# A change to a kernel

A Trainium2 kernel in raw Bass. Each change is traced through the code before it is run; then its result is given, and at the end why.

## The inputs

From the reference program:

~~~python
D_MODEL = 1024
BATCH = 1
SEQ = 1024
DEPTH = 1
N_ATTN_HEADS = 8
ATTN_HEAD_DIM = 64
N_KV_GROUPS = 2
Q_LORA_RANK = 256
N_IDX_HEADS = 8
IDX_HEAD_DIM = 64
TOPK_MAX = 256
Q_BLOCK = 128
N_BUCKETS = 32
MAX_DISTANCE = 128
N_REC_HEADS = 4
REC_HEAD_DIM = 128
CHUNK = 64
FFN_HIDDEN = -(-8 * D_MODEL // (3 * 256)) * 256
ATTN_WIDTH = N_ATTN_HEADS * ATTN_HEAD_DIM
KV_WIDTH = N_KV_GROUPS * ATTN_HEAD_DIM
IDX_Q_WIDTH = N_IDX_HEADS * IDX_HEAD_DIM
REC_WIDTH = N_REC_HEADS * REC_HEAD_DIM
IN_SPLITS = [Q_LORA_RANK, KV_WIDTH, KV_WIDTH, IDX_HEAD_DIM, N_IDX_HEADS,
             REC_WIDTH, REC_WIDTH, REC_WIDTH, REC_WIDTH, 2 * D_MODEL]
IN_WIDTH = sum(IN_SPLITS)
IN_POINTS = [int(p) for p in np.cumsum(IN_SPLITS)[:-1]]
EPS = 1e-6
kernel_name = "hybrid_dsa_hgrn2_gated_block"
_drawn_inputs = setup_inputs
def setup_inputs(seed: int = 0) -> dict:
    key = jax.random.key(seed)
    ks = jax.random.split(key, 20)
    f32 = jnp.float32
    def w(k, shape, fan_in):
        return jax.random.normal(k, shape, f32) * (fan_in ** -0.5)
    def gain(k, shape):
        return 1.0 + 0.02 * jax.random.normal(k, shape, f32)
    return {
        "x": jax.random.normal(ks[0], (BATCH, SEQ, D_MODEL), f32),
        "c": jax.random.normal(ks[1], (BATCH, D_MODEL), f32),
        "w_ada": w(ks[2], (DEPTH, D_MODEL, 6 * D_MODEL), D_MODEL),
        "b_ada": 0.02 * jax.random.normal(ks[3], (DEPTH, 6 * D_MODEL), f32),
        "norm1_w": gain(ks[4], (DEPTH, D_MODEL)),
        "w_in": w(ks[5], (DEPTH, D_MODEL, IN_WIDTH), D_MODEL),
        "q_norm_w": gain(ks[6], (DEPTH, Q_LORA_RANK)),
        "w_uq": w(ks[7], (DEPTH, Q_LORA_RANK, ATTN_WIDTH), Q_LORA_RANK),
        "w_uq_idx": w(ks[8], (DEPTH, Q_LORA_RANK, IDX_Q_WIDTH), Q_LORA_RANK),
        "rel_bias": 0.5 * jax.random.normal(ks[9], (N_BUCKETS, N_ATTN_HEADS), f32),
        "lb_logits": 0.5 * jax.random.normal(ks[10], (DEPTH + 1, REC_WIDTH), f32),
        "rec_norm_w": gain(ks[11], (DEPTH, REC_HEAD_DIM)),
        "w_branch_attn": w(ks[12], (DEPTH, ATTN_WIDTH, D_MODEL), ATTN_WIDTH),
        "w_branch_rec": w(ks[13], (DEPTH, REC_WIDTH, D_MODEL), REC_WIDTH),
        "w_out": w(ks[14], (DEPTH, D_MODEL, D_MODEL), D_MODEL),
        "norm2_w": gain(ks[15], (DEPTH, D_MODEL)),
        "w_ffn_gate": w(ks[16], (DEPTH, D_MODEL, FFN_HIDDEN), D_MODEL),
        "w_ffn_up": w(ks[17], (DEPTH, D_MODEL, FFN_HIDDEN), D_MODEL),
        "w_ffn_down": w(ks[18], (DEPTH, FFN_HIDDEN, D_MODEL), FFN_HIDDEN),
        "final_norm_w": gain(ks[19], (D_MODEL,)),
    }
def setup_inputs(seed=0):
    import zlib
    import numpy as np
    out = dict(_drawn_inputs(seed))
    spreads = {}
    factors = {'norm1_w': 5.87,
     'q_norm_w': 8.0,
     'lb_logits': 5.801,
     'rec_norm_w': 8.0,
     'norm2_w': 15.811,
     'final_norm_w': 7.777,
     'rel_bias': 6.254}
    for name, (base, spread) in spreads.items():
        noise = np.random.default_rng([zlib.crc32(name.encode()), seed]).standard_normal(out[name].shape)
        drawn = base * np.exp(spread * noise) if base else spread * noise
        out[name] = __import__('jax').numpy.asarray(drawn.astype(out[name].dtype))
    for name, factor in factors.items():
        out[name] = (out[name] * factor).astype(out[name].dtype)
    return out
~~~

## The kernel

This version passes the check below. Parts that the changes do not touch are left out, as marked.

~~~python
import math
from contextlib import ExitStack
import numpy as np
import concourse.bass as bass
from concourse import mybir
F32 = mybir.dt.float32
F32R = mybir.dt.float32r
I32 = mybir.dt.int32
U8 = mybir.dt.uint8
ALU = mybir.AluOpType
ACT = mybir.ActivationFunctionType
AX = mybir.AxisListType
P = 128
SEQ = 1024
D = 1024
KD = D // P
NT = SEQ // P
HALF = 512
NH = 8
HD = 64
LORA = 256
# ... lines 22 to 29 left out
EPS = 1e-6
C_CQ, C_K, C_V, C_KI, C_WI = 0, 256, 384, 512, 576
C_RQ, C_RF, C_RI, C_RG, C_GATE = 584, 1096, 1608, 2120, 2632
# ... lines 33 to 36 left out
class Ring:
    def __init__(self, slots):
        self.order, self.src, self.dst, self.slot, self.full, self.free = [], {}, {}, {}, {}, {}
        self.fills, self.last = [0] * slots, [(None, None)] * slots
    def add(self, name, slot, src, dst, done, over=None):
        self.order.append(name)
        self.src[name], self.dst[name], self.slot[name] = src, dst, slot
        self.fills[slot] += len(dst) if isinstance(dst, list) else 1
        self.full[name] = 16 * self.fills[slot]
        free = {}
        for s in over or [slot]:
            now, before = self.last[s]
            if now != done:
                now, before = done, now
            self.last[s] = (now, before)
            if before:
                free[before[0].name] = max(before, free.get(before[0].name, before), key=lambda x: x[1])
        self.free[name] = list(free.values())
# ... lines 55 to 58 left out
def build(nc, ctx, T):
    def sb(name, shape, dt=F32):
        return ctx.enter_context(nc.sbuf_tensor(name, shape, dt))
    def sem(name):
        return ctx.enter_context(nc.semaphore(name))
# ... lines 64 to 69 left out
    def at(off, *dims):
        n = 1
        for d in dims:
            n *= d
        ap = arena[:, off:off + n]
        if len(dims) == 2:
            ap = ap.rearrange("p (a b) -> p a b", a=dims[0])
        if len(dims) == 3:
            ap = ap.rearrange("p (a b c) -> p a b c", a=dims[0], b=dims[1])
        return ap
    A0, B0, C0, D0, E0, F0, G0, H0 = 0, 8192, 12288, 16384, 20480, 25088, 29184, 43520
# ... lines 81 to 87 stand in the diff
    kT = [at(D0, SEQ), at(D0 + 1024, SEQ)]
    kiT = at(D0 + 2048, SEQ)
    v_tok = at(D0 + 3072, NT, P)
# ... lines 91 to 93 left out
    cqT = at(G0 + 2048, 2, SEQ)
# ... lines 95 to 98 left out
    sgT = [at(G0 + 1024 * i, SEQ) for i in range(2)]
    rqT = [at(G0 + 2048 + 1024 * i, SEQ) for i in range(2)]
    kkT = at(G0 + 4096, SEQ)
    cumT = at(G0 + 5120, SEQ)
    expT = [at(G0 + 6144 + 1024 * i, SEQ) for i in range(2)]
    zT = [at(G0 + 8192 + 1024 * i, SEQ) for i in range(2)]
    bias_rev = at(G0 + 8192, NH, 256)
# ... lines 106 to 112 stand in the diff
    o_sq = at(G0 + 4096, NT * RW)
    s_buf = [at(G0 + 4096 + 1024 * i, SEQ) for i in range(2)]
    p_buf = [at(G0 + 6144 + 1024 * i, SEQ) for i in range(2)]
# ... lines 116 to 144 left out
    ring_uq = [at(H0 + 1024 * i, 2, 512) for i in range(4)]
# ... lines 146 to 149 left out
    c_wide = sb("c_wide", [P, KD, P])
# ... lines 151 to 157 left out
    ss = sb("ss", [P, 64])
    rstd = sb("rstd", [P, 64])
# ... lines 160 to 163 left out
    lvl_mask = sb("lvl_mask", [P, 8, P], U8)
# ... lines 165 to 179 left out
    bank = [pp[i // 2][:, (i % 2) * 512:(i % 2) * 512 + 512] for i in range(8)]
# ... lines 181 to 195 left out
    mask_loaded = sem("mask_loaded")
# ... lines 197 to 208 left out
    brow_ready = sem("brow_ready")
    pj_full = sem("pj_full")
# ... lines 211 to 224 stand in the diff
    sc_added = sem("sc_added")
    sc_masked = sem("sc_masked")
# ... lines 227 to 241 left out
    ks_read = sem("ks_read")
    ada_loaded = [sem(f"ada_loaded{j}") for j in range(4)]
    part_full = sem("part_full")
    part_ready = sem("part_ready")
# ... lines 246 to 248 left out
    turned_dve = sem("turned_dve")
    h_ready = sem("h_ready")
    hT_hi_ready = sem("hT_hi_ready")
    hT_lo_first = sem("hT_lo_first")
    hT_lo_second = sem("hT_lo_second")
# ... lines 254 to 259 stand in the diff
    cum_ready = sem("cum_ready")
    diff_ready = sem("diff_ready")
# ... lines 262 to 267 left out
    lv_full = sem("lv_full")
    lv_free = sem("lv_free")
# ... lines 270 to 277 stand in the diff
    grow_ready = sem("grow_ready")
    near_ready = sem("near_ready")
# ... lines 280 to 301 left out
    res_full = sem("res_full")
    res_gated = sem("res_gated")
# ... lines 304 to 311 stand in the diff
    h2_hi_ready = sem("h2_hi_ready")
    h2_ready = sem("h2_ready")
# ... lines 314 to 318 left out
    dn_gated = sem("dn_gated")
# ... lines 320 to 336 stand in the diff
    ring = Ring(4)
    ADA_COLS = [0, D, HALF, D + HALF] + [D * part + HALF * j for part in (3, 4, 2, 5) for j in range(2)]
# ... lines 339 to 343 left out
    E = {}
    def plan_split(name, src, dst):
        s = len(ring.order) % 2
        E[name] = len(E)
        ring.add(name, s, src(s), dst(s), (e_lo_ready, len(E)))
    def plan_tile(name, c0):
        plan_split(name, lambda s: wtile(w_in, c0), lambda s: ring_buf[:, s])
# ... lines 351 to 356 left out
    def plan_rf_rq(h):
        plan_tile(("rf", h), C_RF + h * P)
        plan_tile(("rq", h), C_RQ + h * P)
    def plan_gates(q):
        for j in range(4):
            plan_tile(("gate", q, j), C_GATE + (4 * q + j) * P)
# ... lines 363 to 372 stand in the diff
    plan_gates(0)
    plan_rf_rq(2)
    plan_gates(1)
    plan_rf_rq(3)
    plan_gates(2)
    plan_gates(3)
    plan_ada(4, 12)
# ... lines 380 to 386 stand in the diff
    def split_views(name):
        e, s = E[name], ring.slot[name]
        if name[0] == "a":
            cut = lambda ap: ap.rearrange("p (k c) -> p k c", c=512)[:, :, 0:LORA + P + NIH]
# ... lines 391 to 400 left out
    def split_hi(act, n, i=0, per=0):
# ... lines 402 to 404 left out
        act.activation(w_hi[n % 2][:, :], raw[:, n % 4, :], ACT.Copy).then_inc(hi_ready, 1)
# ... lines 406 to 433 left out
    def _(sp):
# ... lines 435 to 445 left out
        sp.dma_start(rb_sb[:, :], T["rel_bias"]).then_inc(rb_loaded, 16)
        sp.dma_start(bk_sb, T["bucket_steps"]).then_inc(rb_loaded, 16)
        for t in range(NT):
            sp.dma_start(x_tok[:, t, :], x_d[t]).then_inc(x_loaded[t], 16)
        sp.dma_start(mask_wide.bitcast(I32), T["level_masks"].rearrange("p (u t) -> p u t", u=8)).then_inc(mask_loaded, 16)
        def load(name):
# ... lines 452 to 454 left out
            for to, of in zip(dst, src) if isinstance(dst, list) else [(dst, src)]:
                sp.dma_start(to, of).then_inc(ring_full[ring.slot[name]], 16)
        def load_from(a, b):
            for name in ring.order[ring.order.index(a):ring.order.index(b)]:
                load(name)
        def ada_columns(j):
            for q in range(4):
# ... lines 462 to 479 stand in the diff
            sp.wait_ge(spilled[i], 16 * 8)
# ... lines 481 to 485 left out
        for r, c0 in enumerate((2 * D, 5 * D)):
            sp.dma_start(gb_rows[:, r, :], T["b_ada"][:, c0:c0 + D].broadcast_to([P, D])).then_inc(gb_loaded, 16)
# ... lines 488 to 544 left out
        for hf in range(2):
# ... lines 546 to 560 left out
    def _(pool):
# ... lines 562 to 571 left out
        def second_rest(k):
            pool.wait_ge(hT_hi_ready, k + 1)
            pool.tensor_tensor(hT_lo[:, k, HALF:SEQ], h_raw[:, k, HALF:SEQ], hT_hi[:, k, HALF:SEQ].bitcast(F32), ALU.subtract).then_inc(hT_lo_second, 1)
        def split_rests(a, b):
            for e in range(E[a], E[b] + 1):
                name = E_NAMES[e]
# ... lines 578 to 598 stand in the diff
            if h:
                pool.wait_ge(ro_full, 2 * h)
            pool.tensor_scalar(kkT, sgT[h % 2], -1.0, 1.0, ALU.mult, ALU.add).then_inc(kk_ready, 1)
# ... lines 602 to 604 left out
        def differences(h, u):
# ... lines 606 to 618 left out
            nb = SEQ // (2 * m)
# ... lines 620 to 626 stand in the diff
        forget(1)
        split_rests(("rg", 2), ("gate", 0, 0))
# ... lines 629 to 672 left out
    def _(act):
        steps = [0]
        def link(ins):
            steps[0] += 1
            ins.then_inc(act_step, 1)
            act.wait_ge(act_step, steps[0])
        def evac(g, out, in_, f=ACT.Copy, **kw):
            act.wait_ge(pj_full, g + 1)
            act.activation(out, in_, f, **kw).then_inc(pj_free, 1)
        hi_done = [0]
        def split_to(last):
            while hi_done[0] <= last:
                e = hi_done[0]
                name = E_NAMES[e]
                raw_tile, hi, _ = split_views(name)
                act.wait_ge(ring_full[ring.slot[name]], ring.full[name])
                if e >= 2:
                    act.wait_ge(*E_USED[e - 2])
                act.activation(hi, raw_tile, ACT.Copy).then_inc(e_hi_ready, 1)
                hi_done[0] += 1
# ... lines 693 to 698 left out
        act.activation(c_act[:, :], vcol[:, V_C:V_C + KD], ACT.Silu).then_inc(cact_ready, 1)
        act.wait_ge(brow_full, 1)
        act.activation(brow[:, :], bank[6][0:NH, 0:384], ACT.Copy).then_inc(brow_ready, 1)
        for half in range(2):
            for t in range(4 * half, 4 * half + 4):
                act.wait_ge(x_loaded[t], 16)
# ... lines 705 to 712 stand in the diff
            act.activation(h_raw[:, k, hf * HALF:(hf + 1) * HALF], bank[2 + g % 4], ACT.Copy).then_inc(turned_act, 1)
        act.wait_ge(lb_ready, 1)
        act.activation(lb_e[:, :], lb_e[:, :], ACT.Exp).then_inc(lbe_ready, 1)
        def part_copy(j):
# ... lines 717 to 732 stand in the diff
        for k in range(4, KD):
            round_h(k)
        for hf in range(2):
            cols = slice(hf * HALF, (hf + 1) * HALF)
            act.wait_ge(pj_full, G_B + hf + 1)
            act.activation(kT[0][0:HD, cols], bank[hf][0:HD, :], ACT.Copy)
            act.activation(kT[1][HD:P, cols], bank[hf][HD:P, :], ACT.Copy).then_inc(pj_free, 1)
        split_to(E[("a", 0)])
        for hf in range(2):
            evac(G_B + 2 + hf, kiT[:, hf * HALF:(hf + 1) * HALF], bank[2 + hf])
        split_to(E[("a", 1)])
        def wait_rows(n, t):
            if t == 7:
                act.wait_ge(rows_used, 4 * (n + 1))
            else:
# ... lines 748 to 753 stand in the diff
            if t >= 3:
                act.wait_ge(cqsq_done, t - 2)
# ... lines 756 to 767 stand in the diff
            spills[0] += 1
            if n >= 2:
                act.wait_ge(spilled[n % 2], 16 * (n // 2))
            if in_ is None:
                evac(g, over[n % 2], bank[g % 2], f)
                act.wait_ge(pj_free, g + 1)
            else:
                act.activation(over[n % 2], in_, f).then_inc(ks_read, 1)
                act.wait_ge(ks_read, g)
# ... lines 777 to 779 left out
        for b in SCORED:
            n = P * (b + 1)
            for h in range(NIH):
                act.wait_ge(sc_full, i + 1)
                if i >= 2:
# ... lines 785 to 790 stand in the diff
        def rfq(h):
            for k, (dst, f) in enumerate(((sgT[h % 2], ACT.Sigmoid), (rqT[h % 2], ACT.Silu))):
                split_ahead((("rf", "rq")[k], h))
                for hf in range(2):
                    g = G_RFQ[h] + 2 * k + hf
                    evac(g, dst[:, hf * HALF:(hf + 1) * HALF], bank[g % 2], f)
        def logf(h):
            act.wait_ge(f_ready, h + 1)
            act.wait_ge(kk_ready, h + 1)
            act.activation(sgT[h % 2], sgT[h % 2], ACT.Ln).then_inc(g_ready, 1)
# ... lines 801 to 816 left out
        def last_keys(h):
            for k in range(2):
                act.wait_ge(kl_full, 2 * h + k + 1)
                act.activation(kl_tok[:, 4 * k:4 * k + 4, :], bank[2 + k].rearrange("p (c t) -> p c t", t=P),
                               ACT.Copy).then_inc(kl_free, 1)
        def rec_out(h):
            for k in range(2):
                act.wait_ge(ro_full, 2 * h + k + 1)
                act.activation(ri_tok[:, 4 * k:4 * k + 4, h * P:(h + 1) * P], bank[2 + k].rearrange("p (c t) -> p c t", t=P),
                               ACT.Copy).then_inc(ro_free, 1)
        gT = gates_d.rearrange("(m p) t -> m p t", p=P)
        def half(x):
# ... lines 829 to 833 left out
            if name[0] == "gate":
                to_dram(g, ACT.Sigmoid, gT[4 * name[1] + name[2], :, cols])
            elif name[0] == "rf":
                evac(g, sgT[name[1] % 2][:, cols], bank[g % 2], ACT.Sigmoid)
# ... lines 838 to 846 stand in the diff
        rfq(1)
        split_to(E[("gate", 0, 0)])
# ... lines 849 to 852 left out
        for h in range(RH):
# ... lines 854 to 860 left out
            for i in range(UNITS):
# ... lines 862 to 865 left out
                for x in half_after(h, i):
                    half(x)
# ... lines 868 to 875 stand in the diff
            act.activation(rec_hi[:, h, k * HALF:(k + 1) * HALF], bank[2 + n % 2], ACT.Copy,
                           scale=vcol[:, V_RN:V_RN + 1]).then_inc(rt_free, 1)
        for j in range(4):
            act.wait_ge(bias_full, j + 1)
            act.activation(bias8[:, 2 * j:2 * j + 2, :], bank[j % 2].rearrange("p (h j) -> p h j", h=2), ACT.Copy).then_inc(bias_ready, 1)
# ... lines 881 to 898 left out
        def attn_out(b):
            act.wait_ge(at_full, b + 1)
            act.activation(attn_hi[:, :, ORDER[b] * P:(ORDER[b] + 1) * P], bank[b % 2].rearrange("p (c t) -> p c t", t=P), ACT.Copy).then_inc(attn_hi_ready, 1)
# ... lines 902 to 912 left out
        def stationary_hi(st, src):
            hi = mix_hi if st < ST_DN else hid_hi
            act.activation(hi[st % 2][:, :], src, ACT.Copy).then_inc(st_hi, 1)
        def square(t):
            act.wait_ge(x1_ready, t + 1)
            if t:
                act.wait_ge(sq4_done, t)
# ... lines 920 to 927 stand in the diff
                for t in range(4):
# ... lines 929 to 936 left out
        for g in range(2 * KD):
# ... lines 938 to 943 left out
            act.activation(h2_hi[:, k, hf * HALF:(hf + 1) * HALF], h2_tmp[g % 2], ACT.Copy).then_inc(h2_hi_ready, 1)
        def two_hidden(i):
            for j in range(2):
                for hf in range(2):
# ... lines 948 to 953 left out
                    act.activation(silu_buf[2 * j + hf], bank[4 * j + hf], ACT.Silu).then_inc(silu_ready, 1)
# ... lines 955 to 967 left out
        def final_sums(hf):
            for t in range(4 * hf, 4 * hf + 4):
                act.wait_ge(x2_ready, t + 1)
# ... lines 971 to 978 stand in the diff
        down_steps(1, range(2))
# ... lines 980 to 986 left out
    def _(pe):
        def use(name):
            pe.wait_ge(ring_full[ring.slot[name]], ring.full[name])
        def product(out, pairs):
            for k, (a, b) in enumerate(pairs):
                last = pe.matmul(out, a, b, start=(k == 0), stop=(k == len(pairs) - 1))
            return last
# ... lines 994 to 1003 left out
        def ada_chunk(j, out):
            for q in range(4):
                use(("ada", j, q))
                for k in range(2):
                    last = pe.matmul(out, c_wide[:, 2 * q + k, :], ring_uq[ring.slot[("ada", j, q)]][:, k, :], start=(q + k == 0), stop=(q == 3 and k == 1))
# ... lines 1009 to 1019 stand in the diff
            for c in range(4):
                last = pe.matmul(bank[7][:, P + 4 * j + c:P + 4 * j + c + 1], part_sb[j % 2][:, c * P:(c + 1) * P], pick[:, :], start=True, stop=True)
            last.then_inc(col_full, 1)
        for g in range(16):
            hf, k = divmod(g, KD)
            pe.wait_ge(xn_ready, 4 * hf + 4)
            if g >= 4:
                pe.wait_ge(turned_dve if g % 2 else turned_act, (g - 4) // 2 + 1)
            turn4(bank[2 + g % 4], [x_tok[:, 4 * hf + t, k * P:(k + 1) * P] for t in range(4)]).then_inc(tr_full, 1)
        pe.wait_ge(cwide_ready, 1)
        pe.wait_ge(vcol_ready, 1)
        pe.wait_ge(pick_ready, 1)
        ada_parts(0)
        ada_cols(0)
        ada_parts(1)
        ada_cols(1)
        def key_part(name, b0, ks):
            e = E[name]
            pe.wait_ge(e_lo_ready, e + 1)
            for k in ks:
                pe.wait_ge(hT_lo_first, k + 1)
                pe.wait_ge(hT_lo_second, k + 1)
                for hf in range(2):
# ... lines 1043 to 1045 left out
                    if k == KD - 1:
                        last.then_inc(pj_full, 1)
# ... lines 1048 to 1058 stand in the diff
            for q in range(4):
                e = E[(name, q)]
# ... lines 1061 to 1068 left out
                    elif q == 3:
                        last.then_inc(ks_full, 1)
# ... lines 1071 to 1081 stand in the diff
            for hf in range(2):
# ... lines 1083 to 1093 stand in the diff
            turn4(bank[2 + n], [cq_tok[:, 4 * hf + t, kk * P:(kk + 1) * P] for t in range(4)]).then_inc(cqt_full, 1)
        use("uqi")
# ... lines 1096 to 1103 stand in the diff
            m, hf = divmod(x, 2)
            g = G_UQ + x
            pe.wait_ge(pj_free, g - 1)
            product(bank[g % 2], [(w_q[:, k, m * P:(m + 1) * P], cqT[:, k, hf * HALF:(hf + 1) * HALF]) for k in range(2)]).then_inc(pj_full, 1)
# ... lines 1108 to 1120 left out
        def rfq(h):
            one_tile(("rf", h), G_RFQ[h])
            one_tile(("rq", h), G_RFQ[h] + 2)
        def half(x):
# ... lines 1125 to 1153 left out
        def rec_first(h):
# ... lines 1155 to 1157 left out
            else:
                pe.wait_ge(sc_relu, len(SCORED) * NIH)
                pe.wait_ge(ks_read, 3 * NT)
# ... lines 1161 to 1169 left out
        def rec_last(h):
            pe.wait_ge(lv_free, LV * h + LV)
            pe.wait_ge(state_ready, h + 1)
            for k in range(2):
                for c in range(4 * k, 4 * k + 4):
                    pairs = [(pT_rec[:, c, :], ri_tok[:, c, h * P:(h + 1) * P])]
                    if c:
# ... lines 1177 to 1183 stand in the diff
        rfq(1)
        pe.wait_ge(pj_free, G_RFQ[1] + 4)
        pe.wait_ge(ks_read, 2 * NT)
# ... lines 1187 to 1316 left out
        def hidden(j, m, hf, i=0):
# ... lines 1318 to 1355 left out
    def _(dve):
        steps = [0]
        def link(ins):
            steps[0] += 1
            ins.then_inc(dve_step, 1)
            dve.wait_ge(dve_step, steps[0])
        link(dve.memset(scan_gate[:, :], 1.0))
        link(dve.memset(scan_gate[:, 0:SEQ:P], 0.0))
        link(dve.memset(pT_rec, 0.0))
        dve.wait_ge(vt_full, 1)
# ... lines 1366 to 1373 stand in the diff
        dve.tensor_tensor(lb_e[:, 0:RH], lb0, lb[:, :], ALU.subtract)
        dve.tensor_tensor(lb_e[:, RH:2 * RH], lb1, lb[:, :], ALU.subtract).then_inc(lb_ready, 1)
        dve.wait_ge(ident_ready, 1)
        dve.tensor_reduce(pick[:, :], ident[:, 0:P:32], AX.X, ALU.add).then_inc(pick_ready, 1)
        def turned(g):
            hf, k = divmod(g, KD)
            dve.wait_ge(tr_full, g + 1)
# ... lines 1381 to 1388 stand in the diff
        for g in range(1, 16, 2):
# ... lines 1390 to 1394 left out
        dve.tensor_scalar(one_lb[:, :], lb[:, :], -1.0, 1.0, ALU.mult, ALU.add).then_inc(lb_ready, 1)
# ... lines 1396 to 1404 left out
        dve.wait_ge(ident_ready, 1)
# ... lines 1406 to 1411 stand in the diff
            dve.wait_ge(turned_act, 8)
            dve.wait_ge(turned_dve, 8)
            dve.wait_ge(col_full, 2 * half + 2)
            link(dve.tensor_tensor(mod[:, four], a[:, 0:4], vcol[:, V_BADA + 4 * half:V_BADA + 4 * half + 4], ALU.add))
            link(dve.tensor_tensor(gain1[:, four], a[:, 4:8], vcol[:, V_BADA + 8 + 4 * half:V_BADA + 12 + 4 * half], ALU.add))
            dve.scalar_tensor_tensor(gain1[:, four], gain1[:, four], 1.0, vcol[:, V_N1 + 4 * half:V_N1 + 4 * half + 4], ALU.add, ALU.mult).then_inc(mod_read, 1)
            dve.wait_ge(mod_read, half + 1)
            for k in range(4 * half, 4 * half + 4):
                dve.tensor_scalar(h_raw[:, k, :], h_raw[:, k, :], gain1[:, k:k + 1], mod[:, k:k + 1], ALU.mult, ALU.add).then_inc(h_ready, 1)
                if k % 4:
# ... lines 1422 to 1429 stand in the diff
            kk, hf = divmod(n, 2)
            dve.wait_ge(cqt_full, n + 1)
            dve.tensor_scalar(cqT[:, kk, hf * HALF:(hf + 1) * HALF], bank[2 + n], vcol[:, V_QN + kk:V_QN + kk + 1], None,
                              ALU.mult).then_inc(cqt_free, 1)
        topk_steps = [0, 0, 0]
        i = 0
        for b in SCORED:
            n = P * (b + 1)
            for h in range(NIH):
# ... lines 1439 to 1441 left out
                else:
                    dve.wait_ge(sc_added, i)
                    ins = dve.scalar_tensor_tensor(W[b], relu_buf[i % 2][:, 0:n], wi[:, b, h:h + 1], W[b], ALU.mult, ALU.add)
                ins.then_inc(sc_added, 1)
                i += 1
        def topk(blocks, first=0, last=TOPK // 8):
# ... lines 1448 to 1463 left out
            for j, b in enumerate(blocks):
                dve.wait_ge(topk_step, topk_steps[j])
                dve.tensor_scalar(W[b], W[b], (PICKED + NONCAUSAL) / 2, MASKED, ALU.is_gt, ALU.mult).then_inc(topk_done, 1)
        def cumulate(h):
# ... lines 1468 to 1470 left out
            dve.tensor_tensor_scan(cumT, scan_gate[:, :], sgT[h % 2], 0.0, ALU.mult, ALU.add).then_inc(cum_ready, 1)
        def weigh(h, u):
# ... lines 1473 to 1475 left out
            e = expT[n % 2]
# ... lines 1477 to 1483 stand in the diff
            if u == 1:
# ... lines 1485 to 1487 left out
                dve.tensor_tensor(z, kkT, e, ALU.mult).then_inc(z_ready, 1)
# ... lines 1489 to 1496 left out
            dve.tensor_tensor(z4[:, :, 1, :], q4[:, :, 1, :], e4[:, :, 1, :], ALU.mult).then_inc(z_ready, 1)
# ... lines 1498 to 1511 left out
        def carry(h):
            for c in range(NT - 1):
                if c % 4 == 0:
                    dve.wait_ge(u_full, 2 * h + c // 4 + 1)
                add = bank[4 + c // 4][:, (c % 4) * P:(c % 4 + 1) * P]
                if c == 0:
                    link(dve.tensor_copy(states[:, 1, :], add))
                else:
                    ins = dve.scalar_tensor_tensor(states[:, c + 1, :], states[:, c, :], decay[:, c:c + 1], add, ALU.mult, ALU.add)
# ... lines 1521 to 1534 left out
        for h in range(RH):
# ... lines 1536 to 1548 left out
            place(h, 7)
# ... lines 1550 to 1557 stand in the diff
        dve.wait_ge(on_ready, 1)
        dve.wait_ge(rg_loaded, 16)
        dve.tensor_tensor(rg_tok, ri_tok, rg_tok, ALU.mult).then_inc(on_ready, 1)
# ... lines 1561 to 1564 left out
        dve.tensor_tensor(g1_row, pp[2][:, :], gb_rows[:, 0, :], ALU.add).then_inc(grow_ready, 1)
        dve.tensor_tensor(g2_row, pp[3][:, :], gb_rows[:, 1, :], ALU.add).then_inc(grow_ready, 1)
        dve.wait_ge(on_ready, 2)
        for n in range(2 * RH):
# ... lines 1569 to 1571 left out
            dve.scalar_tensor_tensor(rec_lo[:, h, cols], bank[2 + n % 2], vcol[:, V_RN:V_RN + 1], rec_hi[:, h, cols].bitcast(F32),
                                     ALU.mult, ALU.subtract).then_inc(rt_lo, 1)
# ... lines 1574 to 1628 left out
        for m in range(KD):
# ... lines 1630 to 1632 left out
            for r in range(2):
                dve.wait_ge(w_used if r else y_full, m + 1)
                ins = dve.tensor_tensor(y_tmp[:, r, :], pp[2 * (m % 2) + r][:, :], gate_in[m % 2][:, r, :], ALU.mult)
            ins.then_inc(y_gated, 1)
            dve.wait_ge(y_gated, m + 1)
            dve.tensor_tensor(mixT[:, m * SEQ:(m + 1) * SEQ], y_tmp[:, 0, :], y_tmp[:, 1, :], ALU.add).then_inc(mix_ready, 1)
# ... lines 1639 to 1643 left out
        def gate_rows(t, full, last_step, tmp, gate, gated, added):
# ... lines 1645 to 1650 left out
            dve.tensor_tensor(tmp[t % 2], pp[t % 4][:, :], gate, ALU.mult).then_inc(gated, 1)
        def gate_res(t):
# ... lines 1653 to 1660 stand in the diff
            for t in range(4 * hf, 4 * hf + 4):
                dve.tensor_scalar(xn2[t], x1[:, t, :], rstd[:, 8 + t:9 + t], None, ALU.mult).then_inc(xn2_ready, 1)
# ... lines 1663 to 1690 left out
        for hf in range(2):
# ... lines 1692 to 1699 left out
        def two_hidden(i):
            for j in range(2):
                split_lo(dve, S_FF + 2 * j + 2, i, 4)
                for hf in range(2):
# ... lines 1704 to 1708 left out
                    dve.tensor_tensor(hidT[:, bass.ds(i * (2 * SEQ) + (j * SEQ + hf * HALF), HALF)], bank[4 * j + 2 + hf], silu_buf[2 * j + hf],
                                      ALU.mult).then_inc(hid_ready, 1)
# ... lines 1711 to 1719 left out
        def gate_down(t):
# ... lines 1721 to 1728 stand in the diff
        down_steps(0, range(2))
# ... lines 1730 to 1778 left out
~~~

## The check

Each version is built for the chip and then run in the instruction-level simulator with its race detector on. The run must end, and the outputs must be finite and agree with the reference within bounds. A version can fail by a data race, a semaphore race, a deadlock, NaN or inf, wrong values, a read of memory that it has not written, or a refusal by the build. The simulator fills memory that was never written with NaN and refuses most reads of bytes that still belong to an earlier tile.

## Change 1, to the kernel above

~~~diff
--- before.py
+++ after.py
@@ -81,7 +81,7 @@
     hT_hi, hT_lo = rounded("hT_hi", A0, KD, SEQ), rounded("hT_lo", B0, KD, SEQ)
     x_tok = at(G0, NT, D)
     h_raw = own("h_raw", B0, KD, SEQ)
-    ada_buf = [at(o, KD, HALF) for o in (D0, F0, G0, G0 + 4096)]
+    ada_buf = [at(o, KD, HALF) for o in (D0, F0, A0 + 4096, G0 + 8192)]
     part_sb = [at(E0 + 3072 + HALF * i, HALF) for i in range(2)]
     qT = at(B0, 4, SEQ)
     qiT = at(F0, 4, SEQ)
@@ -106,7 +106,7 @@
     flip = at(G0 + 10240, P)
     qaT = at(G0 + 10240, SEQ)
     gb_rows = at(G0 + 11264, 2, D)
-    mask_wide = at(G0 + 11264, 8, P)
+    mask_wide = at(G0 + 13312, 8, P)
     kl_tok = at(G0 + 11264, NT, P)
     pT_rec = at(G0 + 12288, NT, P)
     states = at(G0 + 13312, NT, P)
@@ -211,14 +211,12 @@
     pj_free = sem("pj_free")
     tr_full = sem("tr_full")
     xsq_done = sem("xsq_done")
-    std1_done = sem("std1_done")
-    ssum1 = sem("ssum1")
+    root_ready = sem("root_ready")
+    mean_ready = sem("mean_ready")
     xn_ready = sem("xn_ready")
     lbe_ready = sem("lbe_ready")
     lb_ready = sem("lb_ready")
     cqsq_done = sem("cqsq_done")
-    ssum2 = sem("ssum2")
-    std2_done = sem("std2_done")
     cqn_ready = sem("cqn_ready")
     sc_full = sem("sc_full")
     sc_relu = sem("sc_relu")
@@ -254,6 +252,8 @@
     cqt_full = sem("cqt_full")
     cqt_free = sem("cqt_free")
     k_copied = sem("k_copied")
+    qi_full = sem("qi_full")
+    qi_free = sem("qi_free")
     f_ready = sem("f_ready")
     kk_ready = sem("kk_ready")
     g_ready = sem("g_ready")
@@ -270,8 +270,6 @@
     ro_full = sem("ro_full")
     ro_free = sem("ro_free")
     osq_ready = sem("osq_ready")
-    ssum3 = sem("ssum3")
-    std3_done = sem("std3_done")
     on_ready = sem("on_ready")
     rt_full = sem("rt_full")
     rt_free = sem("rt_free")
@@ -304,8 +302,6 @@
     x1_ready = sem("x1_ready")
     x1_stored = [sem(f"x1_stored{i}") for i in range(2)]
     sq4_done = sem("sq4_done")
-    ssum4 = sem("ssum4")
-    std4_done = sem("std4_done")
     xn2_ready = sem("xn2_ready")
     t2_full = sem("t2_full")
     t2_read = sem("t2_read")
@@ -320,17 +316,18 @@
     x2_ready = sem("x2_ready")
     far_done = sem("far_done")
     sq5_done = sem("sq5_done")
-    ssum5 = sem("ssum5")
-    std5_done = sem("std5_done")
     y_ready = sem("y_ready")
     out_stored0 = sem("out_stored0")
     out_stored = sem("out_stored")
     fin_loaded = sem("fin_loaded")
     block = ctx.enter_context(nc.Block())
     G_B = 0
-    G_UQI = G_B + 4
-    G_UQ = G_UQI + 8
-    G_RFQ = [G_UQ + 8, G_UQ + 12, G_UQ + 24, G_UQ + 36]
+    G_RF0 = G_B + 4
+    G_UQ = G_RF0 + 2
+    G_RQ0 = G_UQ + 8
+    G_RFQ = [None, G_RQ0 + 2, G_RQ0 + 14, G_RQ0 + 26]
+    RF_DONE = [G_RF0 + 2] + [g + 2 for g in G_RFQ[1:]]
+    RQ_DONE = [G_RQ0 + 2] + [g + 4 for g in G_RFQ[1:]]
     G_GATE = [g + 4 for g in G_RFQ[1:]]
     G_GATE.append(G_GATE[2] + 8)
     G_END = G_GATE[3] + 8
@@ -363,10 +360,11 @@
     plan_tile("kk", C_K)
     plan_split("ki", lambda s: [wtile(w_in, C_KI, HD)] * 2, lambda s: [ring_buf[:, s, :, 0:HD], ring_buf[:, s, :, HD:P]])
     plan_rows("a", [(C_CQ, 256), (C_V, P), (C_WI, NIH)])
-    for name, done in (("uqi", G_UQI + 8), ("uq", G_UQ + 8)):
+    plan_tile(("rf", 0), C_RF)
+    for name, done in (("uqi", (qi_full, 8)), ("uq", (pj_full, G_UQ + 8))):
         slot = len(ring.order) % 2
-        ring.add(name, slot, T["w_uq_idx" if name == "uqi" else "w_uq"][0].rearrange("(k p) c -> p k c", p=P), ring_uq[slot], (pj_full, done))
-    plan_rf_rq(0)
+        ring.add(name, slot, T["w_uq_idx" if name == "uqi" else "w_uq"][0].rearrange("(k p) c -> p k c", p=P), ring_uq[slot], done)
+    plan_tile(("rq", 0), C_RQ)
     plan_rows("ri", [(C_RI, RW)])
     plan_rf_rq(1)
     plan_rows("rg", [(C_RG, RW)])
@@ -380,7 +378,7 @@
     E_NAMES = list(E)
     E_GROUP = {"kk": G_B, "ki": G_B + 2}
     for h in range(RH):
-        E_GROUP[("rf", h)], E_GROUP[("rq", h)] = G_RFQ[h], G_RFQ[h] + 2
+        E_GROUP[("rf", h)], E_GROUP[("rq", h)] = RF_DONE[h] - 2, RQ_DONE[h] - 2
     for q in range(4):
         E_GROUP.update({("gate", q, j): G_GATE[q] + 2 * j for j in range(4)})
     E_USED = [(pj_full, E_GROUP[n] + 2) if n in E_GROUP else (rows_used, 4 * ("a", "ri", "rg").index(n[0]) + n[1] + 1) for n in E_NAMES]
@@ -462,18 +460,17 @@
                 src = w_ada[2 * q * P:2 * (q + 1) * P, ADA_COLS[j]:ADA_COLS[j] + HALF].rearrange("(k p) c -> p k c", p=P)
                 sp.dma_start(ada_buf[j][:, 2 * q:2 * q + 2, :], src).then_inc(ada_loaded[j], 16)
         ada_columns(0)
+        load_from("kk", ("a", 0))
         ada_columns(1)
-        load_from("kk", ("a", 0))
-        sp.wait_ge(tr_full, 16)
         ada_columns(2)
         ada_columns(3)
         sp.wait_ge(brow_ready, 1)
         sp.dma_start(bias_d, brow[:, :]).then_inc(brow_stored, 16)
-        load_from(("a", 0), "uqi")
+        load_from(("a", 0), ("rf", 0))
         sp.wait_ge(pj_free, G_B + 2)
         sp.dma_start(kT[0][HD:P, :], kT[0][0:HD, :]).then_inc(k_copied, 16)
         sp.dma_start(kT[1][0:HD, :], kT[1][HD:P, :]).then_inc(k_copied, 16)
-        load_from("uqi", ("ada", 4, 0))
+        load_from(("rf", 0), ("ada", 4, 0))
         sp.wait_ge(pj_full, G_END)
         load_from(("ada", 4, 0), ("ada", 5, 0))
         for i in range(2):
@@ -578,21 +575,20 @@
                 raw_tile, hi, lo = split_views(name)
                 pool.wait_ge(e_hi_ready, e + 1)
                 pool.tensor_tensor(lo, raw_tile, hi.bitcast(F32), ALU.subtract).then_inc(e_lo_ready, 1)
-        split_rests("kk", "kk")
-        second_rest(0)
-        second_rest(1)
-        split_rests("ki", "ki")
-        for k in range(2, KD):
+        split_rests("kk", "ki")
+        for k in range(KD):
             second_rest(k)
-        split_rests(("a", 0), ("a", 3))
+        split_rests(("a", 0), ("rf", 0))
         for n, b in enumerate(SCORED):
+            if n == 1:
+                split_rests(("rq", 0), ("rq", 0))
             pool.wait_ge(sc_added, NIH * (n + 1))
             diag = W[b][:, b * P:(b + 1) * P]
             pool.affine_select(out=diag, in_=diag, compare_op=ALU.is_ge, fill=NONCAUSAL, base=0,
                                pattern=[[-1, P]], channel_multiplier=1).then_inc(sc_masked, 1)
         def forget(h):
             pool.wait_ge(lb_ready, 1)
-            pool.wait_ge(pj_free, G_RFQ[h] + 2)
+            pool.wait_ge(pj_free, RF_DONE[h])
             pool.tensor_scalar(sgT[h % 2], sgT[h % 2], one_lb[:, h:h + 1], lb[:, h:h + 1], ALU.mult, ALU.add).then_inc(f_ready, 1)
         def keep(h):
             pool.wait_ge(f_ready, h + 1)
@@ -620,7 +616,6 @@
             ref = a4[:, :, 0, m - 1:m].broadcast_to([P, nb, m])
             pool.tensor_tensor(e4[:, :, 0, :], ref, a4[:, :, 0, :], ALU.subtract)
             pool.tensor_tensor(e4[:, :, 1, :], a4[:, :, 1, :], ref, ALU.subtract).then_inc(diff_ready, 1)
-        split_rests(("rf", 0), ("rq", 0))
         forget(0)
         keep(0)
         split_rests(("ri", 0), ("rg", 1))
@@ -705,8 +700,8 @@
                 if t:
                     act.wait_ge(xsq_done, t)
                 act.activation(sq_junk, x_tok[:, t, :], ACT.Square, accum_out=ss[:, t:t + 1]).then_inc(xsq_done, 1)
-            act.wait_ge(ssum1, half + 1)
-            act.activation(rstd[:, 4 * half:4 * half + 4], ss[:, 8 + 4 * half:12 + 4 * half], ACT.Sqrt).then_inc(std1_done, 1)
+            act.wait_ge(mean_ready, half + 1)
+            act.activation(rstd[:, 4 * half:4 * half + 4], ss[:, 8 + 4 * half:12 + 4 * half], ACT.Sqrt).then_inc(root_ready, 1)
         for g in range(0, 16, 2):
             hf, k = divmod(g, KD)
             act.wait_ge(tr_full, g + 1)
@@ -717,16 +712,14 @@
             act.wait_ge(part_full, j + 1)
             if j >= 2:
                 act.wait_ge(col_full, j - 1)
-            act.activation(part_sb[j % 2], bank[6], ACT.Copy).then_inc(part_ready, 1)
+            act.activation(part_sb[j % 2], bank[6 - j % 2], ACT.Copy).then_inc(part_ready, 1)
         def round_h(k):
             act.wait_ge(h_ready, k + 1)
             act.activation(hT_hi[:, k, :], h_raw[:, k, :], ACT.Copy).then_inc(hT_hi_ready, 1)
         part_copy(0)
+        split_to(E["ki"])
         part_copy(1)
-        split_to(E["kk"])
-        round_h(0)
-        split_to(E["ki"])
-        for k in range(1, 4):
+        for k in range(4):
             round_h(k)
         part_copy(2)
         part_copy(3)
@@ -748,6 +741,8 @@
                 act.wait_ge(ks_full, 7 * n + t + 1)
         split_to(E[("a", 3)])
         for t in range(NT):
+            if t == 4:
+                split_to(E[("rf", 0)])
             wait_rows(0, t)
             ps = bank[t]
             act.activation(sq_junk[:, 256 * (t % 4):256 * (t % 4) + LORA], ps[:, 0:LORA], ACT.Square, accum_out=ss[:, 16 + t:17 + t]).then_inc(cqsq_done, 1)
@@ -756,12 +751,14 @@
             act.activation(cq_tok[:, t, :], ps[:, 0:LORA], ACT.Copy)
             act.activation(v_tok[:, t, :], ps[:, 256:384], ACT.Copy)
             act.activation(wi[:, t, :], ps[:, 384:392], ACT.Copy, scale=(NIH ** -0.5) * (HD ** -0.5)).then_inc(ks_read, 1)
-        act.wait_ge(ssum2, 1)
-        act.activation(rstd[:, 16:24], ss[:, 24:32], ACT.Sqrt).then_inc(std2_done, 1)
+        act.wait_ge(mean_ready, 3)
+        act.activation(rstd[:, 16:24], ss[:, 24:32], ACT.Sqrt).then_inc(root_ready, 1)
         for m in range(4):
             for hf in range(2):
-                g = G_UQI + 2 * m + hf
-                evac(g, qiT[:, m, hf * HALF:(hf + 1) * HALF], bank[g % 2])
+                act.wait_ge(qi_full, 2 * m + hf + 1)
+                act.activation(qiT[:, m, hf * HALF:(hf + 1) * HALF], bank[6 + hf], ACT.Copy).then_inc(qi_free, 1)
+        for hf in range(2):
+            evac(G_RF0 + hf, sgT[0][:, hf * HALF:(hf + 1) * HALF], bank[hf], ACT.Sigmoid)
         spills = [0]
         def to_dram(g, f, dst, in_=None, over=spill):
             n = spills[0]
@@ -785,6 +782,8 @@
                     act.wait_ge(sc_added, i - 1)
                 act.activation(relu_buf[i % 2][:, 0:n], pp[1 + i % 3][:, 0:n], ACT.Relu).then_inc(sc_relu, 1)
                 i += 1
+                if i == 12:
+                    split_to(E[("rq", 0)])
                 if i % 6 == 0:
                     x = i // 6 - 1
                     to_dram(G_UQ + x, ACT.Copy, qD[x // 2, :, (x % 2) * HALF:(x % 2 + 1) * HALF], over=spill_q)
@@ -838,9 +837,11 @@
             else:
                 act.wait_ge(z_ready, (name[1] - 1) * UNITS)
                 evac(g, rqT[name[1] % 2][:, cols], bank[g % 2], ACT.Silu)
-        rfq(0)
+        for hf in range(2):
+            evac(G_RQ0 + hf, rqT[0][:, hf * HALF:(hf + 1) * HALF], bank[hf], ACT.Silu)
+        split_to(E[("ri", 0)])
         logf(0)
-        split_to(E[("rf", 1)])
+        split_to(E[("ri", 1)])
         for t in range(NT):
             wait_rows(1, t)
             act.activation(ri_tok[:, t, :], bank[t], ACT.Copy).then_inc(ks_read, 1)
@@ -868,8 +869,8 @@
             rec_out(h)
         act.wait_ge(ro_free, 2 * RH)
         act.activation(o_sq, ri_tok.rearrange("p t c -> p (t c)"), ACT.Square).then_inc(osq_ready, 1)
-        act.wait_ge(ssum3, 1)
-        act.activation(rstd[:, 32:64], ss[:, 32:64], ACT.Sqrt).then_inc(std3_done, 1)
+        act.wait_ge(mean_ready, 4)
+        act.activation(rstd[:, 32:64], ss[:, 32:64], ACT.Sqrt).then_inc(root_ready, 1)
         for n in range(8):
             h, k = divmod(n, 2)
             act.wait_ge(rt_full, n + 1)
@@ -920,8 +921,8 @@
             act.activation(sq_tmp, x1[:, t, :], ACT.Square, accum_out=ss[:, t:t + 1]).then_inc(sq4_done, 1)
             act.dma_start(x1_d[t], x1[:, t, :]).then_inc(x1_stored[t // 4], 16)
         def root(hf):
-            act.wait_ge(ssum4, hf + 1)
-            act.activation(rstd[:, 4 * hf:4 * hf + 4], ss[:, 8 + 4 * hf:12 + 4 * hf], ACT.Sqrt).then_inc(std4_done, 1)
+            act.wait_ge(mean_ready, hf + 5)
+            act.activation(rstd[:, 4 * hf:4 * hf + 4], ss[:, 8 + 4 * hf:12 + 4 * hf], ACT.Sqrt).then_inc(root_ready, 1)
         for i in range(2 * KD):
             th, k = divmod(i, KD)
             if i == 13:
@@ -971,8 +972,8 @@
                 if t:
                     act.wait_ge(sq5_done, t)
                 act.activation(sq2_tmp, x1b[:, t, :], ACT.Square, accum_out=ss[:, 16 + t:17 + t]).then_inc(sq5_done, 1)
-            act.wait_ge(ssum5, hf + 1)
-            act.activation(rstd[:, 16 + 4 * hf:20 + 4 * hf], ss[:, 24 + 4 * hf:28 + 4 * hf], ACT.Sqrt).then_inc(std5_done, 1)
+            act.wait_ge(mean_ready, hf + 7)
+            act.activation(rstd[:, 16 + 4 * hf:20 + 4 * hf], ss[:, 24 + 4 * hf:28 + 4 * hf], ACT.Sqrt).then_inc(root_ready, 1)
         down_steps(0, range(2))
         with act.Fori(0, DN_LOOP) as i:
             down_steps(0, range(2, 6), i)
@@ -1009,11 +1010,11 @@
                 last.then_inc(ada_done, 1)
         def ada_parts(j):
             pe.wait_ge(ada_loaded[j], 64)
-            pe.wait_ge(part_ready if j else brow_ready, j or 1)
+            pe.wait_ge(part_ready if j >= 2 else brow_ready, j - 1 if j >= 2 else 1)
             for r in range(2):
                 for g in range(4):
                     k = 4 * r + g
-                    last = pe.matmul(bank[6][32 * g:32 * g + 32, :], c_wide[:, k, 0:32], ada_buf[j][:, k, :], start=(r == 0), stop=(r == 1))
+                    last = pe.matmul(bank[6 - j % 2][32 * g:32 * g + 32, :], c_wide[:, k, 0:32], ada_buf[j][:, k, :], start=(r == 0), stop=(r == 1))
             last.then_inc(part_full, 1)
         def ada_cols(j):
             pe.wait_ge(part_ready, j + 1)
@@ -1048,11 +1049,11 @@
         pe.wait_ge(turned_act, 8)
         pe.wait_ge(turned_dve, 8)
         key_part("kk", 0, range(4))
+        ada_parts(2)
+        ada_parts(3)
+        ada_cols(2)
+        ada_cols(3)
         key_part("ki", 2, range(4))
-        ada_parts(2)
-        ada_cols(2)
-        ada_parts(3)
-        ada_cols(3)
         key_part("kk", 0, range(4, KD))
         key_part("ki", 2, range(4, KD))
         def token_major(n, name, width):
@@ -1071,11 +1072,6 @@
         pe.wait_ge(pj_free, G_B + 4)
         pe.wait_ge(mod_read, 2)
         token_major(0, "a", LORA + P + NIH)
-        def featmajor(g0, w, rhs, kn):
-            for hf in range(2):
-                g = g0 + hf
-                pe.wait_ge(pj_free, g - 1)
-                product(bank[g % 2], [(w(k), rhs[:, k, hf * HALF:(hf + 1) * HALF]) for k in range(kn)]).then_inc(pj_full, 1)
         def one_tile(name, g0):
             e = E[name]
             pe.wait_ge(e_lo_ready, e + 1)
@@ -1083,11 +1079,14 @@
                 g = g0 + hf
                 if g >= 2:
                     pe.wait_ge(pj_free, g - 1)
+                if g - G_RF0 in (0, 1):
+                    pe.wait_ge(ks_read, g - G_RF0 + 1)
                 if g - G_RFQ[1] in (0, 1):
                     pe.wait_ge(ks_read, NT + 1 + g % 2)
                 cols = slice(hf * HALF, (hf + 1) * HALF)
                 split_product(bank[g % 2], [(e_hi[e % 2][:, k * P:(k + 1) * P], e_lo[e % 2][:, k * P:(k + 1) * P],
                                              hT_hi[:, k, cols], hT_lo[:, k, cols]) for k in range(KD)]).then_inc(pj_full, 1)
+        one_tile(("rf", 0), G_RF0)
         pe.wait_ge(cqn_ready, 1)
         for n in range(4):
             kk, hf = divmod(n, 2)
@@ -1096,8 +1095,11 @@
         w_qi = ring_uq[ring.slot["uqi"]]
         pe.wait_ge(cqt_free, 4)
         for m in range(4):
-            featmajor(G_UQI + 2 * m, lambda k: w_qi[:, k, m * P:(m + 1) * P], cqT, 2)
-        pe.wait_ge(pj_free, G_UQI + 8)
+            for hf in range(2):
+                if m:
+                    pe.wait_ge(qi_free, 2 * m + hf - 1)
+                product(bank[6 + hf], [(w_qi[:, k, m * P:(m + 1) * P], cqT[:, k, hf * HALF:(hf + 1) * HALF]) for k in range(2)]).then_inc(qi_full, 1)
+        pe.wait_ge(qi_free, 8)
         use("uq")
         w_q = ring_uq[ring.slot["uq"]]
         def query_half(x):
@@ -1177,7 +1179,7 @@
                         pairs.append((qaT[:, c * P:(c + 1) * P], states[:, c, :]))
                     last = product(bank[2 + k][:, (c % 4) * P:(c % 4 + 1) * P], pairs)
                 last.then_inc(ro_full, 1)
-        rfq(0)
+        one_tile(("rq", 0), G_RQ0)
         pe.wait_ge(pj_free, G_RFQ[1])
         pe.wait_ge(sc_relu, len(SCORED) * NIH)
         token_major(1, "ri", RW)
@@ -1366,8 +1368,6 @@
         dve.tensor_copy(vcol[:, :], bank[7][:, 0:V_END]).then_inc(vcol_ready, 1)
         dve.wait_ge(cact_ready, 1)
         dve.tensor_copy(c_wide[:, :, :], c_act[:, :].unsqueeze(2).broadcast_to([P, KD, P])).then_inc(cwide_ready, 1)
-        dve.wait_ge(mask_loaded, 16)
-        link(dve.tensor_copy(lvl_mask[:, :, :], mask_wide.bitcast(I32)))
         dve.wait_ge(vcol_ready, 1)
         lb0, lb1 = vcol[:, V_LB:V_LB + RH], vcol[:, V_LB + RH:V_LB + 2 * RH]
         link(dve.tensor_tensor(lb[:, :], lb0, lb1, ALU.max))
@@ -1381,8 +1381,8 @@
             dve.tensor_copy(h_raw[:, k, hf * HALF:(hf + 1) * HALF], bank[2 + g % 4]).then_inc(turned_dve, 1)
         for half in range(2):
             dve.wait_ge(xsq_done, 4 * half + 4)
-            dve.tensor_scalar(ss[:, 8 + 4 * half:12 + 4 * half], ss[:, 4 * half:4 * half + 4], 1.0 / D, EPS, ALU.mult, ALU.add).then_inc(ssum1, 1)
-            dve.wait_ge(std1_done, half + 1)
+            dve.tensor_scalar(ss[:, 8 + 4 * half:12 + 4 * half], ss[:, 4 * half:4 * half + 4], 1.0 / D, EPS, ALU.mult, ALU.add).then_inc(mean_ready, 1)
+            dve.wait_ge(root_ready, half + 1)
             link(dve.reciprocal(rstd[:, 8 + 4 * half:12 + 4 * half], rstd[:, 4 * half:4 * half + 4]))
             for t in range(4 * half, 4 * half + 4):
                 dve.tensor_scalar(x_tok[:, t, :], x_tok[:, t, :], rstd[:, 8 + t:9 + t], None, ALU.mult).then_inc(xn_ready, 1)
@@ -1406,6 +1406,8 @@
         def first_rest(k):
             dve.wait_ge(hT_hi_ready, k + 1)
             dve.tensor_tensor(hT_lo[:, k, 0:HALF], h_raw[:, k, 0:HALF], hT_hi[:, k, 0:HALF].bitcast(F32), ALU.subtract).then_inc(hT_lo_first, 1)
+        dve.wait_ge(mask_loaded, 16)
+        link(dve.tensor_copy(lvl_mask[:, :, :], mask_wide.bitcast(I32)))
         for half in range(2):
             four = slice(4 * half, 4 * half + 4)
             a = bank[7][:, P + 8 * half:P + 8 * half + 8]
@@ -1422,8 +1424,8 @@
                     first_rest(k - 1)
             first_rest(4 * half + 3)
         dve.wait_ge(ks_read, NT)
-        dve.tensor_scalar(ss[:, 24:32], ss[:, 16:24], 1.0 / LORA, EPS, ALU.mult, ALU.add).then_inc(ssum2, 1)
-        dve.wait_ge(std2_done, 1)
+        dve.tensor_scalar(ss[:, 24:32], ss[:, 16:24], 1.0 / LORA, EPS, ALU.mult, ALU.add).then_inc(mean_ready, 1)
+        dve.wait_ge(root_ready, 3)
         link(dve.reciprocal(rstd[:, 24:32], rstd[:, 16:24]))
         dve.tensor_tensor(cq_tok, cq_tok, rstd[:, 24:32].unsqueeze(2).broadcast_to([P, NT, LORA]), ALU.mult).then_inc(cqn_ready, 1)
         for n in range(4):
@@ -1477,7 +1479,7 @@
             if u == 0:
                 if h:
                     dve.wait_ge(ro_full, 2 * h)
-                dve.wait_ge(pj_free, G_RFQ[h] + 4)
+                dve.wait_ge(pj_free, RQ_DONE[h])
                 dve.tensor_tensor(qaT, q, e, ALU.mult).then_inc(z_ready, 1)
                 return
             z = zT[(nz + u - 1) % 2]
@@ -1550,8 +1552,8 @@
             choose(h, 7)
         dve.wait_ge(osq_ready, 1)
         link(dve.tensor_reduce(ss[:, 32:64], o_sq.rearrange("p (n c) -> p n c", c=P), AX.X, ALU.add))
-        dve.tensor_scalar(ss[:, 32:64], ss[:, 32:64], 1.0 / P, EPS, ALU.mult, ALU.add).then_inc(ssum3, 1)
-        dve.wait_ge(std3_done, 1)
+        dve.tensor_scalar(ss[:, 32:64], ss[:, 32:64], 1.0 / P, EPS, ALU.mult, ALU.add).then_inc(mean_ready, 1)
+        dve.wait_ge(root_ready, 4)
         link(dve.reciprocal(rstd[:, 32:64], rstd[:, 32:64]))
         o3 = at(F0, NT * RH, P)
         dve.tensor_tensor(o3, o3, rstd[:, 32:64].unsqueeze(2).broadcast_to([P, NT * RH, P]), ALU.mult).then_inc(on_ready, 1)
@@ -1653,8 +1655,8 @@
             gate_rows(t, res_full, S_WO + KD * (t // 4 + 1), res_tmp, g1_row, res_gated, x1_ready)
         def norm2(hf):
             dve.wait_ge(sq4_done, 4 * hf + 4)
-            dve.tensor_scalar(ss[:, 8 + 4 * hf:12 + 4 * hf], ss[:, 4 * hf:4 * hf + 4], 1.0 / D, EPS, ALU.mult, ALU.add).then_inc(ssum4, 1)
-            dve.wait_ge(std4_done, hf + 1)
+            dve.tensor_scalar(ss[:, 8 + 4 * hf:12 + 4 * hf], ss[:, 4 * hf:4 * hf + 4], 1.0 / D, EPS, ALU.mult, ALU.add).then_inc(mean_ready, 1)
+            dve.wait_ge(root_ready, hf + 5)
             link(dve.reciprocal(rstd[:, 8 + 4 * hf:12 + 4 * hf], rstd[:, 4 * hf:4 * hf + 4]))
             if hf == 0:
                 dve.wait_ge(x1_stored[0], 16 * 4)
@@ -1721,8 +1723,8 @@
             gate_rows(t, dn_full, S_DN + KF * (t // 4 + 1), res2_tmp, g2_row, dn_gated, x2_ready)
         def final_norm(hf):
             dve.wait_ge(sq5_done, 4 * hf + 4)
-            dve.tensor_scalar(ss[:, 24 + 4 * hf:28 + 4 * hf], ss[:, 16 + 4 * hf:20 + 4 * hf], 1.0 / D, EPS, ALU.mult, ALU.add).then_inc(ssum5, 1)
-            dve.wait_ge(std5_done, hf + 1)
+            dve.tensor_scalar(ss[:, 24 + 4 * hf:28 + 4 * hf], ss[:, 16 + 4 * hf:20 + 4 * hf], 1.0 / D, EPS, ALU.mult, ALU.add).then_inc(mean_ready, 1)
+            dve.wait_ge(root_ready, hf + 7)
             link(dve.reciprocal(rstd[:, 24 + 4 * hf:28 + 4 * hf], rstd[:, 16 + 4 * hf:20 + 4 * hf]))
             for t in range(4 * hf, 4 * hf + 4):
                 dve.scalar_tensor_tensor(x1b[:, t, :], x1b[:, t, :], rstd[:, 24 + t:25 + t], fin_row, ALU.mult, ALU.mult).then_inc(y_ready, 1)
~~~

### Trace

1. The diff, in order.
- `ada_buf[2]` and `[3]` move from `G0`, `G0 + 4096` to `A0 + 4096`, `G0 + 8192`. `mask_wide` moves to `G0 + 13312`.
- The `ssumN`/`stdN_done` pairs merge into `mean_ready` and `root_ready`. `qi_full` and `qi_free` are new.
- Group numbers: `G_RF0`, `G_RQ0`, `RF_DONE` and `RQ_DONE` appear; `G_UQI` goes.
- Ring: `("rf", 0)` comes before `uqi`, and `("rq", 0)` after `uq`.
- SP: `kk` to `ki` load before `ada_columns(1)`, and `sp.wait_ge(tr_full, 16)` is removed.
- Pool: the order of the splits changes, with `rq` 0 inside the SCORED loop.
- ACT: `part_copy` reads `bank[6 - j % 2]`. The `ki` split comes before `part_copy(1)`; the `uqi` evacuations read banks 6 and 7; the `rf` 0 evacuation is early and the `rq` 0 one late.
- PE: `ada_parts(j)` writes bank 6 or 5 and its wait is loosened. Parts 2 and 3 are back to back. `one_tile(("rf", 0))` comes before the cq turns, and the `uqi` products use banks 6 and 7.
- DVE: the `lvl_mask` copy moves later, the semaphores are renamed, and `RQ_DONE` is used.

2. Arena moves. `ada_buf` takes 8*512 = 4096 elements. `A0 + 4096` is 4096..8192, which is `hT_hi` for k = 4..7. Its writer is `round_h(4)` onward on ACT, after `part_copy(3)`, which waits `part_full` 4, so PE has finished reading `ada_buf[2]`. Closed. `G0 + 8192` is 37376..41472. `x_tok` ends at 37376, so dropping the `tr_full` wait is sound against `x_tok`. `pT_rec`, memset early, starts at 41472 and touches nothing. `mask_wide` is 42496..43520, ending exactly at `H0` and clear of `pT_rec`. The places of `sq_junk`, `bk_sb` and `cq_tok` are left out, so nothing is concluded about them.

3. Merged semaphores. `mean_ready` has one producer, DVE, and `root_ready` has one, ACT. The values are 1, 2 for norm 1, 3 for cq, 4 for the recurrent norm, 5, 6 for `hf + 5`, and 7, 8 for `hf + 7`. Each wait matches the count of increments in program order, and each mean waits for the previous root through DVE. No ambiguity arises.

4. PSUM in the modulation parts. `ada_parts(0)` writes bank 6 after `brow_ready` 1, when ACT has read `bank[6]`. `ada_parts(1)` now writes `bank[6 - 1]` = bank 5. Who used bank 5 before? The transposes write `bank[2 + g % 4]`; for g = 3, 7, 11, 15 that is bank 5. The reader for odd g is DVE: `dve.tensor_copy(h_raw[...], bank[2 + g % 4]).then_inc(turned_dve, 1)`.

5. Which wait covers the read for g = 15? On PE, turn g = 15 waits `turned_dve` (15-4)//2+1 = 6, which is g = 11. Turns 13 (bank 3) and 15 (bank 5) are still to be read. PE then waits `cwide_ready`, `vcol_ready` and `pick_ready`. All three are incremented by DVE before its loop `for g in range(1, 16, 2)`. `ada_parts(0)` waits `ada_loaded[0]` 64 and `brow_ready` 1. `ada_cols(0)` waits `part_ready` 1. `ada_parts(1)` waits `ada_loaded[1]` 64 and `brow_ready` 1.

6. Could `part_ready` 1 carry the DVE read indirectly? ACT reaches `part_copy(0)` after its even turns (banks 2 and 4), after `act.wait_ge(lb_ready, 1)`, and after `part_full` 1. The first `lb_ready` increment is on DVE's `lb_e[:, RH:2 * RH]` subtraction, before the turned loop; the second comes after it and ACT does not ask for it there. So ACT learns nothing of turn 15. The even turns wait only on `tr_full`, which is PE's.

7. Could `ada_loaded[1]` carry it? SP issues columns 0, then `kk` and `ki`, the first fills of slots 0 and 1, then columns 1. The old `tr_full` wait would have concerned only PE transposes, and no `turned_dve` wait is printed on SP. The waits `pe.wait_ge(turned_act, 8)` and `pe.wait_ge(turned_dve, 8)` stand before `key_part("kk", ...)`, which is after `ada_parts(1)`. The old version kept every part in bank 6, so these later waits sufficed. Now DVE's read of bank 5 and PE's write to bank 5, partitions 0..127, have no order. By the Trainium skill's PSUM page, a TensorE write against a VectorE read in one bank and quadrant collides, with no arbitration.

8. Is the overlap merely theoretical? In time, parts 0 and its columns sit between, so DVE often finishes first and the values may well be right. The ordering is still absent, and a detector that follows semaphores sees it on any schedule.

9. Remaining part order. `ada_parts(2)` waits `part_ready` 1 for bank 6, and `ada_parts(3)` waits 2 for bank 5. `part_copy(2)` waits `col_full` 1 before overwriting `part_sb[0]`, and `part_copy(3)` waits 2. PE runs parts 2, parts 3, cols 2, cols 3; ACT copies 2 and 3 need only `col_full` 1 and 2. No cycle.

10. `rf` 0: the indices are kk 0, ki 1, a 2..5, rf 6, rq 7. The split of 6 at t = 4 waits `rows_used` 3, which the row pass supplies. `one_tile` with `G_RF0` = 4 waits `pj_free` 3, 4 and `ks_read` 1, 2, which free banks 0 and 1. ACT evacuates it after all eight `qi_full` evacuations. PE does not wait on `rf`'s `pj_free` before `uqi`, so there is no cycle. `uqi` uses banks 6 and 7 after `cqn_ready`, which follows `ks_read` 8, so the row sums are read. `qi_free` 2m+hf-1 is the right bank's previous read.

11. `rq` 0 loads into `uqi`'s slot after `qi_full` 8. ACT splits it at i = 12 and Pool before its second mask; Pool's first mask needs only `sc_added` 8. No cycle is seen.

12. Weighing: the bookkeeping of counts holds up, but bank 5 for `ada_parts(1)` against DVE's turn 15 is unordered on every schedule and comes early in the run. The forecast is a reported data race in PSUM; unseen arena overlaps could only add another race.

Verdict before the run: it fails with a data race (chance of passing: 5 in 100).

### Result

The version failed with a data race.

~~~text
PsumBankConflict: PSUM bank conflict (core 0): PE WRITE(pp2) and the earlier DVE READ(pp2) both use PSUM bank 5, partitions 0-31, and nothing orders them: the earlier instruction is DVE instruction #29 and engine PE is only synchronized with DVE instructions through #27.
Prior Instruction I-8662 : DVE TensorCopy wait:S[tr_full]>=16 out=[dt.float32@h_raw_51_set+7680:[[8192, 128], [1, 512]]] in=[dt.float32@pp2_set+512:[[1024, 128], [1, 512]]]  update:S[turned_dve]++1
Current Instruction I-2925 :  PE Matmult wait:S[brow_ready]>=1 out=[dt.float32@pp2_set+512:[[1024, 32], [1, 512]]] in=[dt.float32@arena_set+25088:[[47616, 128], [1, 512]], dt.float32@c_wide_set:[[1024, 128], [1, 32]]] start_tensor_calc=True stop_tensor_calc=False tile_size=(128, 32) tile_position=(0, 0) 
~~~

## Trying a fix

Steps 4 to 7 found it. DVE instruction #29, with `tr_full` at 16, is turn 15's copy; #27 is turn 11, the sixth `turned_dve`. The PE write is `ada_parts(1)` in bank 5. It needs `turned_dve` 8, asked there so that bank 5 stays in use.

~~~diff
--- before.py
+++ after.py
@@ -1012,4 +1012,6 @@
             pe.wait_ge(ada_loaded[j], 64)
             pe.wait_ge(part_ready if j >= 2 else brow_ready, j - 1 if j >= 2 else 1)
+            if j == 1:
+                pe.wait_ge(turned_dve, 8)
             for r in range(2):
                 for g in range(4):
~~~

The eight odd turns each raise `turned_dve`, so 8 covers turn 15's read before the first write to bank 5. Those copies need `tr_full`, which PE has already raised, so no cycle arises. Part 3 reuses bank 5 behind `part_ready` 2. The remaining risk is a second fault: the new places of `ada_buf` and `mask_wide` may meet early users in left-out lines. That weighs less than the clean counts. Chance of passing: 83 in 100.

The patched version deadlocked.

~~~text
DeadlockException: Deadlock detected!
simulate(): machine quiescent with 54 timeline(s) still parked — deadlock:
  core 0 I-1404: parked on SemWait { wait: SyncWait { sync_type: semaphore, id: 158, ant_name: Some("ks_full"), wait_mode: sem_ge_imm, wait_value: Some(8), wait_reg: None }, receive_overhead_ns: 8 }
  core 0 I-1406: parked on DeviceAcquire { device: Engine { engine: Activation, component: WAIT_STAGE }, role: OTHER, parts: DeviceParts { mask: 65535, mode: 0 } }
  core 0 I-1408: parked on DeviceAcquire { device: Engine { engine: Activation, component: WAIT_STAGE }, role: OTHER, parts: DeviceParts { mask: 65535, mode: 0 } }
  core 0 I-1410: parked on DeviceAcquire { device: Engine { engine: Activation, component: WAIT_STAGE }, role: OTHER, parts: DeviceParts { mask: 65535, mode: 0 } }
[cut]
~~~

### A second try, on top of the first

The bank 5 conflict is gone, and a deadlock that it hid shows. The message is cut; its first entry awaits `ks_full` 8, which is `wait_rows(1, 0)` on ACT: 7 * 1 + 0 + 1. Step 11 stopped before this point. PE raises `ks_full` only at q == 3 of `token_major(1, "ri", RW)`, so it needs all four `ri` tiles. With kk 0, ki 1, a 2..5, rf 6, rq 7, `ri` is 8..11. Change 1 cut ACT's split from `("rf", 1)`, index 12, to `("ri", 1)`, index 9. Tiles 10 and 11 would be split only after the rows that need them. The repair must split through `("ri", 3)` before the rows; the old `("rf", 1)` does, and keeps the early split of `("ri", 0)`. `("a", 3)` is split before its rows.

~~~diff
--- before.py
+++ after.py
@@ -842,5 +842,5 @@
         split_to(E[("ri", 0)])
         logf(0)
-        split_to(E[("ri", 1)])
+        split_to(E[("rf", 1)])
         for t in range(NT):
             wait_rows(1, t)
~~~

Indices 10, 11 and 12 wait `rows_used` 5, 6 and 7, raised by PE's passes over `ri` 0, 1 and 2. Those passes need Pool's rests, which follow `forget(0)` and `keep(0)`, but likely no row copy on ACT: its last wait before them, `pj_free` 16, is met by the `rq` evacuations. So the chain closes. Later phases have not run under this change, so an overlap or a count in left-out lines remains the risk. Chance of passing: 80 in 100.

The patched version passed the check.

The run confirms that both hunks together pass in the simulator; the patched version was not run on a chip. The patch cures both faults. It gives up the start of `ada_parts(1)` before DVE's last turn copy, and the shortened split target. The first forecast's "clean counts" is false: `split_to(E[("ri", 1)])` left two tiles short. The second forecast guessed at the left-out waits of `token_major`. It also calls `pj_free` 16 the last wait before those passes, but `pe.wait_ge(sc_relu, len(SCORED) * NIH)` stands after it on PE. ACT meets that wait in its scoring loop, before the `rq` evacuations, so the chain still closes there.

## Why change 1 failed

The Trainium skill's PSUM page gives the rule: two engines on one bank and quadrant must be ordered, since the hardware neither arbitrates nor stalls. Before the change each part used bank 6, which the 16 turns into `bank[2 + g % 4]` do not touch, so a later wait sufficed. A chip would be exposed too: an overlap raises `PSUM_COLLISION` and can corrupt the read, though timing may hide it.

The second fault's rule: an engine must not wait for a result that depends on work standing later in its own program. The old split target kept all four `ri` tiles ahead of the row wait.

The trace in hindsight. The forecast was right about the first fault. Steps 4 to 7 decided it, and the message confirms their pair.

Step 1 omitted the edit from `split_to(E[("rf", 1)])` to `split_to(E[("ri", 1)])`, so step 12's "the bookkeeping of counts holds up" is false. Its "unseen arena overlaps could only add another race" missed the deadlock that the race hid, which the first try then met.

Step 8's "DVE often finishes first" is a guess about timing. Step 2 left the places of `sq_junk`, `bk_sb` and `cq_tok` open as left out. The patched version's run reports no conflict from them in the simulator.

To carry over. When a PSUM product moves to another bank, find the last access to that bank and quadrant, read or write, on every other engine and check that the writer's waits reach it, directly or through another engine. When a split-ahead target is shortened, check that it still covers every tile the next row wait needs.
